# Modulation projections moved from vector/scalar accumulation to accumulating PE matmuls, with wider weight loads and a shared padded condition tile

A Trainium2 kernel in Tile, reviewed for correctness before it was run.

## The reference

~~~python
import jax, jax.numpy as jnp
from jax import lax
import numpy as np
D_MODEL = 1024
BATCH = 1
SEQ = 1024
DEPTH = 2
CTX_LEN = 256
GRID_W = 64
HEAD_DIM = 64
D_MIX = D_MODEL
D_CONV = D_MIX // 4
D_RET = D_MIX // 4
D_FNET = D_MIX // 4
D_NAT = D_MIX // 4
N_RET_HEADS = D_RET // HEAD_DIM
N_NAT_HEADS = D_NAT // HEAD_DIM
N_FNET_GROUPS = 4
FNET_GROUP = D_FNET // N_FNET_GROUPS
CHUNK = 128
WIN_H = 8
WIN_W = 16
D_FF = 2816
ROPE_BASE = 10000.0
EPS = 1e-6
NEG = -1e30
D_IN = 3 * D_CONV + 4 * D_RET + D_FNET + 3 * D_NAT
GROUP_OFFSETS = tuple(int(v) for v in np.cumsum([0, 3 * D_CONV, 4 * D_RET, D_FNET, 3 * D_NAT]))
kernel_name = 'hybrid_diffusion_block'
f32 = jnp.float32
def rmsnorm(x, g):
    xf = x.astype(f32)
    y = xf * lax.rsqrt(jnp.mean(xf * xf, -1, keepdims=True) + EPS)
    return (y * g.astype(f32)).astype(x.dtype)
def dwconv3(u, w):
    up = jnp.pad(u, ((0, 0), (1, 1), (0, 0)))
    return up[:, :-2] * w[0] + up[:, 1:-1] * w[1] + up[:, 2:] * w[2]
def axial_rope_tables(n_tok):
    t = jnp.arange(n_tok)
    row = (t // GRID_W).astype(f32)
    col = (t % GRID_W).astype(f32)
    n_freq = HEAD_DIM // 4
    inv = ROPE_BASE ** (-jnp.arange(n_freq, dtype=f32) / n_freq)
    ang = jnp.concatenate([row[:, None] * inv, col[:, None] * inv], -1)
    return jnp.cos(ang), jnp.sin(ang)
def apply_rope(x, cos, sin):
    xf = x.astype(f32)
    x1, x2 = xf[..., :HEAD_DIM // 2], xf[..., HEAD_DIM // 2:]
    cs, sn = cos[None, :, None, :], sin[None, :, None, :]
    return jnp.concatenate([x1 * cs - x2 * sn, x1 * sn + x2 * cs], -1).astype(x.dtype)
def short_conv_mix(p, w):
    u, b, cg = jnp.split(p, 3, -1)
    return b * dwconv3(cg * u, w)
def fourier_mix(p):
    bsz, n, _ = p.shape
    pg = p.astype(f32).reshape(bsz, n, N_FNET_GROUPS, FNET_GROUP)
    f = jnp.fft.fftn(pg, axes=(1, 3), norm='ortho')
    return jnp.real(f).reshape(bsz, n, D_FNET).astype(p.dtype)
def retention_chunkwise(q, k, v, log_gamma, s0):
    bsz, n_tok, nh, hd = q.shape
    n = n_tok // CHUNK
    qc = q.astype(f32).reshape(bsz, n, CHUNK, nh, hd)
    kc = k.astype(f32).reshape(bsz, n, CHUNK, nh, hd)
    vc = v.astype(f32).reshape(bsz, n, CHUNK, nh, hd)
    pos = jnp.arange(CHUNK, dtype=f32)
    diff = pos[:, None] - pos[None, :]
    lg = log_gamma.astype(f32)
    decay = jnp.where(diff >= 0, jnp.exp(lg[:, None, None] * jnp.maximum(diff, 0.0)), 0.0)
    inner = jnp.einsum('bnihd,bnjhd->bnhij', qc, kc) * decay
    y_inner = jnp.einsum('bnhij,bnjhe->bnihe', inner, vc)
    q_decay = jnp.exp(lg[:, None] * (pos + 1.0))
    k_decay = jnp.exp(lg[:, None] * (CHUNK - 1.0 - pos))
    chunk_decay = jnp.exp(lg * CHUNK)[None, :, None, None]
    kv = jnp.einsum('bnjhd,hj,bnjhe->bnhde', kc, k_decay, vc)
    def step(s, kv_n):
        return chunk_decay * s + kv_n, s
    s_final, s_prev = lax.scan(step, s0.astype(f32), jnp.moveaxis(kv, 1, 0))
    s_prev = jnp.moveaxis(s_prev, 0, 1)
    y_cross = jnp.einsum('bnihd,hi,bnhde->bnihe', qc, q_decay, s_prev)
    return (y_inner + y_cross).reshape(bsz, n_tok, nh, hd), s_final
def gated_groupnorm(y, g, dtype):
    mu = jnp.mean(y, -1, keepdims=True)
    var = jnp.mean(jnp.square(y - mu), -1, keepdims=True)
    yn = (y - mu) * lax.rsqrt(var + EPS)
    bsz, n = y.shape[0], y.shape[1]
    return (jax.nn.silu(g.astype(f32)) * yn.reshape(bsz, n, -1)).astype(dtype)
def retention_mix(px, pc, decay_param, cos, sin):
    log_gamma = -jnp.exp(decay_param.astype(f32))
    def heads(t):
        return t.reshape(t.shape[0], t.shape[1], N_RET_HEADS, HEAD_DIM)
    qx, kx, vx, gx = jnp.split(px, 4, -1)
    qc, kc, vc, gc = jnp.split(pc, 4, -1)
    qx, kx, vx = heads(qx), heads(kx), heads(vx)
    qc, kc, vc = heads(qc), heads(kc), heads(vc)
    qx = apply_rope(qx, cos, sin)
    kx = apply_rope(kx, cos, sin) * HEAD_DIM ** -0.5
    kc = kc * HEAD_DIM ** -0.5
    s0 = jnp.zeros((px.shape[0], N_RET_HEADS, HEAD_DIM, HEAD_DIM), f32)
    fl = lambda t: jnp.flip(t, 1)
    yc_f, s_f = retention_chunkwise(qc, kc, vc, log_gamma[0], s0)
    yc_b, s_b = retention_chunkwise(fl(qc), fl(kc), fl(vc), log_gamma[1], s0)
    yx_f, _ = retention_chunkwise(qx, kx, vx, log_gamma[0], s_f)
    yx_b, _ = retention_chunkwise(fl(qx), fl(kx), fl(vx), log_gamma[1], s_b)
    out_x = gated_groupnorm(yx_f + fl(yx_b), gx, px.dtype)
    out_c = gated_groupnorm(yc_f + fl(yc_b), gc, pc.dtype)
    return out_x, out_c
def nat_mix(px, pc, rpb, rows, with_ctx):
    bsz, n_tok, _ = px.shape
    nh, hd = N_NAT_HEADS, HEAD_DIM
    qx, kx, vx = [t.reshape(bsz, n_tok, nh, hd) for t in jnp.split(px, 3, -1)]
    qc, kc, vc = [t.reshape(bsz, pc.shape[1], nh, hd) for t in jnp.split(pc, 3, -1)]
    scale = hd ** -0.5
    kh = min(WIN_H, rows)
    n_cb = GRID_W // WIN_W
    span = 2 * WIN_W
    r = jnp.arange(rows)
    row_idx = jnp.clip(r - kh // 2, 0, rows - kh)[:, None] + jnp.arange(kh)
    cb = jnp.arange(n_cb)
    col_idx = jnp.clip(cb * WIN_W - WIN_W // 2, 0, GRID_W - span)[:, None] + jnp.arange(span)
    q_col = cb[:, None] * WIN_W + jnp.arange(WIN_W)
    q_col_start = jnp.clip(q_col - WIN_W // 2, 0, GRID_W - WIN_W)
    kcol = col_idx[:, None, :]
    in_win = (kcol >= q_col_start[..., None]) & (kcol < q_col_start[..., None] + WIN_W)
    drow = row_idx - r[:, None]
    dcol = jnp.clip(kcol - q_col[:, :, None] + WIN_W - 1, 0, 2 * WIN_W - 2)
    bias = rpb.astype(f32)[:, (drow + WIN_H - 1)[:, None, None, :, None], dcol[None, :, :, None, :]]
    gr = row_idx[:, None, :, None]
    gc = col_idx[None, :, None, :]
    kg = kx.reshape(bsz, rows, GRID_W, nh, hd)[:, gr, gc]
    vg = vx.reshape(bsz, rows, GRID_W, nh, hd)[:, gr, gc]
    qg = (qx * scale).reshape(bsz, rows, n_cb, WIN_W, nh, hd)
    s_loc = jnp.einsum('brcqhd,brckshd->bhrcqks', qg, kg).astype(f32) + bias
    s_loc = jnp.where(in_win[:, :, None, :], s_loc, NEG)
    s_ctx = jnp.einsum('brcqhd,bjhd->bhrcqj', qg, kc).astype(f32)
    n_loc = kh * span
    s_all = jnp.concatenate([s_loc.reshape(s_loc.shape[:5] + (n_loc,)), s_ctx], -1)
    p = jax.nn.softmax(s_all, -1).astype(px.dtype)
    p_loc = p[..., :n_loc].reshape(s_loc.shape)
    o = (jnp.einsum('bhrcqks,brckshe->brcqhe', p_loc, vg)
         + jnp.einsum('bhrcqj,bjhe->brcqhe', p[..., n_loc:], vc))
    y_x = o.reshape(bsz, n_tok, nh * hd)
    if not with_ctx:
        return y_x, None
    s_cc = jnp.einsum('bihd,bjhd->bhij', qc * scale, kc).astype(f32)
    p_cc = jax.nn.softmax(s_cc, -1).astype(pc.dtype)
    y_c = jnp.einsum('bhij,bjhe->bihe', p_cc, vc).reshape(bsz, pc.shape[1], nh * hd)
    return y_x, y_c
def hybrid_mix(px, pc, conv_w, ret_decay, nat_rpb, rows, cos, sin, with_ctx):
    o = GROUP_OFFSETS
    sl = lambda p, i: p[..., o[i]:o[i + 1]]
    ya_x = short_conv_mix(sl(px, 0), conv_w)
    yb_x, yb_c = retention_mix(sl(px, 1), sl(pc, 1), ret_decay, cos, sin)
    yc_x = fourier_mix(sl(px, 2))
    yd_x, yd_c = nat_mix(sl(px, 3), sl(pc, 3), nat_rpb, rows, with_ctx)
    y_x = jnp.concatenate([ya_x, yb_x, yc_x, yd_x], -1)
    if not with_ctx:
        return y_x, None
    y_c = jnp.concatenate([short_conv_mix(sl(pc, 0), conv_w), yb_c, fourier_mix(sl(pc, 2)), yd_c], -1)
    return y_x, y_c
def conv_ffn(h, w_up, w_conv, w_down):
    u = dwconv3(h @ w_up, w_conv)
    a, b = jnp.split(u, 2, -1)
    return (jax.nn.silu(a) * b) @ w_down
def setup_inputs(seed: int = 0) -> dict:
    key = jax.random.key(seed)
    ks = jax.random.split(key, 20)
    D = D_MODEL
    nrm = lambda k, shape, s: jax.random.normal(k, shape, f32) * s
    gain = lambda k: 1.0 + nrm(k, (DEPTH, D), 0.02)
    ret_base = jnp.log(-jnp.log1p(-(2.0 ** (-5.0 - jnp.arange(N_RET_HEADS, dtype=f32)))))
    return {
        'x': nrm(ks[0], (BATCH, SEQ, D), 1.0),
        'c': nrm(ks[1], (BATCH, D), 1.0),
        'ctx': nrm(ks[2], (BATCH, CTX_LEN, D), 1.0),
        'c_ctx': nrm(ks[3], (D,), 1.0),
        'w_mod': nrm(ks[4], (DEPTH, D, 6 * D), 0.3 * D ** -0.5),
        'b_mod': nrm(ks[5], (DEPTH, 6 * D), 0.02),
        'g_pre_mix': gain(ks[6]),
        'g_post_mix': gain(ks[7]),
        'g_pre_ffn': gain(ks[8]),
        'g_post_ffn': gain(ks[9]),
        'w_in': nrm(ks[10], (DEPTH, D, D_IN), D ** -0.5),
        'w_out': nrm(ks[11], (DEPTH, D_MIX, D), D_MIX ** -0.5),
        'conv_w': nrm(ks[12], (DEPTH, 3, D_CONV), 3 ** -0.5),
        'ret_decay': ret_base[None, None, :] + nrm(ks[13], (DEPTH, 2, N_RET_HEADS), 0.1),
        'nat_rpb': nrm(ks[14], (DEPTH, N_NAT_HEADS, 2 * WIN_H - 1, 2 * WIN_W - 1), 0.1),
        'w_up': nrm(ks[15], (DEPTH, D, 2 * D_FF), D ** -0.5),
        'ffn_conv_w': nrm(ks[16], (DEPTH, 3, 2 * D_FF), 3 ** -0.5),
        'w_down': nrm(ks[17], (DEPTH, D_FF, D), D_FF ** -0.5),
    }
def reference(x, c, ctx, c_ctx, w_mod, b_mod, g_pre_mix, g_post_mix, g_pre_ffn, g_post_ffn,
              w_in, w_out, conv_w, ret_decay, nat_rpb, w_up, ffn_conv_w, w_down):
    n_lat = x.shape[1]
    rows = n_lat // GRID_W
    cos, sin = axial_rope_tables(n_lat)
    sc_x = jax.nn.silu(c)
    sc_c = jax.nn.silu(c_ctx)
    for l in range(DEPTH):
        with_ctx = l < DEPTH - 1
        mod_x = (sc_x @ w_mod[l] + b_mod[l])[:, None, :]
        mod_c = sc_c @ w_mod[l] + b_mod[l]
        sh1_x, s1_x, g1_x, sh2_x, s2_x, g2_x = jnp.split(mod_x, 6, -1)
        sh1_c, s1_c, g1_c, sh2_c, s2_c, g2_c = jnp.split(mod_c, 6, -1)
        hx = rmsnorm(x, g_pre_mix[l]) * (1 + s1_x) + sh1_x
        hc = rmsnorm(ctx, g_pre_mix[l]) * (1 + s1_c) + sh1_c
        px = hx @ w_in[l]
        pc = hc @ w_in[l]
        yx, yc = hybrid_mix(px, pc, conv_w[l], ret_decay[l], nat_rpb[l], rows, cos, sin, with_ctx)
        x = x + g1_x * rmsnorm(yx @ w_out[l], g_post_mix[l])
        hx = rmsnorm(x, g_pre_ffn[l]) * (1 + s2_x) + sh2_x
        x = x + g2_x * rmsnorm(conv_ffn(hx, w_up[l], ffn_conv_w[l], w_down[l]), g_post_ffn[l])
        if with_ctx:
            ctx = ctx + g1_c * rmsnorm(yc @ w_out[l], g_post_mix[l])
            hc = rmsnorm(ctx, g_pre_ffn[l]) * (1 + s2_c) + sh2_c
            ctx = ctx + g2_c * rmsnorm(conv_ffn(hc, w_up[l], ffn_conv_w[l], w_down[l]), g_post_ffn[l])
    return x
_drawn_inputs = setup_inputs
def setup_inputs(seed=0):
    import zlib
    import numpy as np
    out = dict(_drawn_inputs(seed))
    spreads = {}
    factors = {'g_pre_mix': 6.5,
     'g_post_mix': 8.0,
     'g_pre_ffn': 7.691,
     'g_post_ffn': 22.081,
     'nat_rpb': 200.0,
     'c_ctx': 2.842,
     'ret_decay': 40.384}
    for name, (base, spread) in spreads.items():
        noise = np.random.default_rng([zlib.crc32(name.encode()), seed]).standard_normal(out[name].shape)
        drawn = base * np.exp(spread * noise) if base else spread * noise
        out[name] = __import__('jax').numpy.asarray(drawn.astype(out[name].dtype))
    for name, factor in factors.items():
        out[name] = (out[name] * factor).astype(out[name].dtype)
    return out
~~~

## The kernel before

This version passed the check below.

Parts that the change does not touch are left out, as marked.

~~~python
import numpy as np
from contextlib import ExitStack
import concourse.bass as bass
from concourse import mybir
F32 = mybir.dt.float32
F32R = mybir.dt.float32r
AF = mybir.ActivationFunctionType
ALU = mybir.AluOpType
AX = mybir.AxisListType.X
PSUM = bass.MemoryType.PSUM
DRAM = bass.MemoryType.DRAM
P = 128
DEPTH = 2
N = 1024
NC = 256
NT = 8
D = 1024
KT = 8
FF = 22
EPS = 1e-6
NEG = -1e30
FG = 2
LG = 4
def build(tc, d, out, dbg=None):
    nc = tc.nc
    act, dve, pool, pe, sp = nc.scalar, nc.vector, nc.gpsimd, nc.tensor, nc.sync
    dbg = dbg or {}
    class Pool:
        def __init__(self, name, **kw):
            self.st = ExitStack()
            self.p = self.st.enter_context(tc.tile_pool(name=name, reuse_waits="tile", **kw))
        def t(self, shape, tag, bufs=None, dt=F32):
            kw = {} if bufs is None else {"bufs": bufs}
            return self.p.tile(shape, dt, tag=tag, name=tag, **kw)
        def close(self):
# ... lines 36 to 40 left out
    xres = [[dram.t([P, D], f"xres{l}_{t}") for t in range(NT + 2)] for l in range(DEPTH - 1)]
    cst = Pool("cst", bufs=1, side="left")
    lay = Pool("lay", bufs=2, side="left")
    hp_ = Pool("h", bufs=1, side="left")
    wp = Pool("w", bufs=1, side="left")
    sm = Pool("sm", bufs=3, side="left")
    psg = Pool("psg", bufs=1, space=PSUM)
    cur = {}
    def psum_phase(name, **tags):
        if cur:
            if cur["tags"] == tags:
                return
            cur["pool"].close()
        cur["pool"] = Pool("ps_" + name, bufs=1, space=PSUM)
        cur["tags"] = tags
    def G():
        return psg.t([P, 512], "G", 2)
    def M1():
        return cur["pool"].t([P, 512], "M1", cur["tags"]["M1"])
    def M2():
        return cur["pool"].t([P, 1024], "M2", cur["tags"]["M2"])
    def B(tag="B"):
        return cur["pool"].t([P, 512], tag, cur["tags"][tag])
    def X():
        return cur["pool"].t([P, 512], "X", cur["tags"]["X"])
    def const(name, shape):
        t = cst.t(shape, "c_" + name)
        sp.dma_start(out=t, in_=d[name])
        return t
    ident = const("ident", [P, P])
    halfneg = cst.t([P, 4], "halfneg")
    dve.memset(halfneg, -0.5)
    sc_c = cst.t([P, KT, 2], "sc_c")
    sp.dma_start(out=sc_c, in_=d["cc"])
    act.activation(sc_c, sc_c, AF.Silu)
    hot = cst.t([P, 33], "hot")
    dve.memset(hot, 0.0)
    dve.memset(hot[:, 1:2], 1.0)
    late = {}
    def late_consts():
        late["pos"] = const("pos", [P, 4])
        late["alt"] = const("alt", [P, 2])
    def raw_tile():
        return wp.t([P, 1024], "RAW", 3)
    def weight(src, scale=1.0):
        raw = raw_tile()
        sp.dma_start(out=raw, in_=src)
        hi = wp.t([P, 1024], "WH", 4, F32R)
        lo = wp.t([P, 1024], "WL", 4, F32R)
        if scale == 1.0:
            act.copy(hi, raw)
            dve.tensor_sub(lo, raw, hi.bitcast(F32))
        else:
            act.activation(hi, raw, AF.Copy, scale=scale)
            dve.scalar_tensor_tensor(lo, raw, scale, hi.bitcast(F32), ALU.mult, ALU.subtract)
        return hi, lo
    class Mod:
        pass
    def mod_cols(l):
        m = Mod()
        m.l = l
        m.mc = lay.t([P, 6, KT, 2], "mc")
        m.par = lay.t([P, 80], "par")
        m.a1 = lay.t([P, KT, 2], "a1")
        m.a2 = lay.t([P, KT, 2], "a2")
        m.gg = lay.t([P, 2, KT, 2], "gg")
        m.fcw = lay.t([P, 2 * FF, 3], "fcw")
        m.cw = lay.t([P, 2, 3], "cw")
        m.lgb = lay.t([P, 2, 4], "lgb")
        m.cd = lay.t([P, 4], "cd")
        sp.dma_start(out=m.par, in_=d["par"][l])
        return m
    def mod_small(m):
        l = m.l
        sp.dma_start(out=m.fcw, in_=d["fcw"][l])
        sp.dma_start(out=m.cw, in_=d["cw"][l])
        rd = d["rd"][l]
        sp.dma_start(out=m.lgb, in_=bass.AP(rd.tensor, rd.offset, [[0, P], [4, 2], [1, 4]]))
        for hh in range(2):
            sp.dma_start(out=m.cd[64 * hh : 64 * hh + 64],
                         in_=bass.AP(rd.tensor, rd.offset + hh, [[0, 64], [2, 4]]))
        act.activation(m.lgb, m.lgb, AF.Exp)
        dve.tensor_scalar_mul(m.lgb, m.lgb, -1.0)
        act.activation(m.cd, m.cd, AF.Exp)
        act.activation(m.cd, m.cd, AF.Exp, scale=-128.0)
    def mod_pool(m, ts, both, acc_tile, w_tile, ahead, tmp_tile=None):
        l = m.l
        work = [(t, j, k) for t in ts for j in range(4) for k in range(KT)]
        ws = {}
        def load(i):
            if i < len(work):
                t, j, k = work[i]
                w = ws[i] = w_tile(i)
                c0 = 2048 * t + 512 * j
                sp.dma_start(out=w, in_=d["w_mod"][l, P * k : P * k + P, c0 : c0 + 512])
        for i in range(ahead):
            load(i)
        later = []
        prs = {}
        def sums(t, j, acc, ns):
            if j == 0:
                prs[t] = X()
            for s in range(ns):
                pe.matmul(prs[t][32 * j : 32 * j + 32, :], hot[:, 1 - s : 33 - s], acc[:, s], start=(s == 0), stop=(s == ns - 1))
            if j == 3:
                mr = acc_tile()[:, 0]
                act.copy(mr, prs.pop(t))
                later.append((i + 2, lambda: mod_out(m, t, mr)))
        for i in range(len(work) + 8):
            if later and (i >= later[0][0] or i >= len(work)):
                later.pop(0)[1]()
            if i >= len(work):
                if not later:
                    return
                yield
                continue
            t, j, k = work[i]
            if k == 0:
                acc = acc_tile()
            load(i + ahead)
            w = ws.pop(i)
            ns = 1 + both(t)
            for s in range(ns):
                if k == 0:
                    act.activation(acc[:, s], w, AF.Copy, scale=sc_c[:, k, s : s + 1])
                elif s and tmp_tile:
                    p = tmp_tile()
                    act.activation(p, w, AF.Copy, scale=sc_c[:, k, s : s + 1])
                    pool.tensor_add(acc[:, s], acc[:, s], p)
                else:
                    dve.scalar_tensor_tensor(acc[:, s], w, sc_c[:, k, s : s + 1], acc[:, s], ALU.mult, ALU.add)
            if k == KT - 1:
                later.append((i + 8, lambda t=t, j=j, acc=acc, ns=ns: sums(t, j, acc, ns)))
            yield
    def mod_out(m, t, mr):
        tp = X()
        for q in range(4):
            pe.transpose(tp[:, P * q : P * q + P], mr[:, P * q : P * q + P], ident)
        tpv = tp.rearrange("p (q j s) -> p q j s", q=4, j=4)
        for jh in range(2):
            s = 2 * t + jh
            for jl in range(2):
                j = 2 * jh + jl
                dve.tensor_tensor(
                    m.mc[:, s, 4 * jl : 4 * jl + 4, :], tpv[:, :, j, 0:2],
                    m.par[:, 8 * s + 4 * jl : 8 * s + 4 * jl + 4].unsqueeze(2).to_broadcast([P, 4, 2]), ALU.add)
        if t == 0:
            dve.tensor_scalar_add(m.a1, m.mc[:, 1], 1.0)
            dve.tensor_tensor(m.a1, m.a1, gpar(m, 0), ALU.mult)
        elif t == 1:
            dve.tensor_tensor(m.gg[:, 0], m.mc[:, 2], gpar(m, 1), ALU.mult)
            gate_rows(m, 0)
        else:
            dve.tensor_scalar_add(m.a2, m.mc[:, 4], 1.0)
            dve.tensor_tensor(m.a2, m.a2, gpar(m, 2), ALU.mult)
            dve.tensor_tensor(m.gg[:, 1], m.mc[:, 5], gpar(m, 3), ALU.mult)
            gate_rows(m, 1)
    def gpar(m, i):
        return m.par[:, 48 + 8 * i : 56 + 8 * i].unsqueeze(2).to_broadcast([P, KT, 2])
    def gate_rows(m, which):
        for s in range(2):
            sp.dma_start(out=grow[m.l][which, s].rearrange("(k p) -> p k", p=P), in_=m.gg[:, which, :, s])
    def gate_tile(m, which, s, dst):
        g = grow[m.l][which, s]
        sp.dma_start(out=dst, in_=bass.AP(g.tensor, g.offset, [[0, P], [1, D]]))
    def rstd_of(ss, n=1, scale=1.0 / D, tag=""):
        r = sm.t([P, 4], "rstd" + tag)
        v = sm.t([P, 4], "var" + tag)
        dve.tensor_scalar(v[:, :n], ss, scale, EPS, ALU.mult, ALU.add)
        pool.tensor_tensor(r[:, :n], v[:, :n], halfneg[:, :n], ALU.pow)
        return r
    def prenorm(x, xn, tag="p"):
# ... lines 213 to 216 left out
    def to_hk(k, xns, hi, lo, a, sh, s, tmp, pt):
        n = len(xns) * P
        for i, xn in enumerate(xns):
            pe.transpose(pt[:, P * i : P * i + P], xn[:, P * k : P * k + P], ident)
        act.activation(tmp[:, :n], pt[:, :n], AF.Identity, bias=sh[:, k, s : s + 1], scale=a[:, k, s : s + 1])
        dve.tensor_copy(hi, tmp[:, :n])
        dve.tensor_sub(lo, tmp[:, :n], hi.bitcast(F32))
    def to_h(xns, hi, lo, a, sh, s, tmp_tile, psum):
        for k in range(KT):
            to_hk(k, xns, hi(k), lo(k), a, sh, s, tmp_tile(), psum())
    def h_tiles():
        hh = [hp_.t([P, N], "H", 16, F32R) for _ in range(KT)]
        hl = [hp_.t([P, N], "H", 16, F32R) for _ in range(KT)]
        return hh, hl
    def hc_tiles():
        return hp_.t([P, KT, NC], "HC", 2, F32R), hp_.t([P, KT, NC], "HC", 2, F32R)
    class Tok:
        def __init__(self, hh=None, hl=None, ch=None, cl=None):
            self.hh, self.hl, self.ch, self.cl = hh, hl, ch, cl
        def cols(self, k, lo, tok):
# ... lines 237 to 240 left out
    LAT = [(0, 0, 512), (0, 512, 512)]
    CTX = [(1, 0, NC)]
    def project(tok, w, c, o, ks=range(KT)):
        hi, lo = w
        for k in ks:
# ... lines 246 to 248 left out
            pe.matmul(o, lo[:, wk], tok.cols(k, 0, c), start=False, stop=(k == KT - 1))
    def fmajor(tok, blk, chunks, evac, scale=1.0):
        hi, lo = weight(blk, scale)
        for ci, c in enumerate(chunks):
            pt = G()
            o = pt[:, : c[2]]
            project(tok, (hi, lo), c, o)
            evac(ci, c, o)
    def tmajor(tok, blks, width, tiles, evac, step=lambda: None):
        ws = [weight(b) for b in blks]
        per = 1024 // width
        for t in tiles:
# ... lines 261 to 263 left out
            for k in range(KT):
                hi, lo = ws[k // per]
                w = slice(width * (k % per), width * (k % per) + width)
                pe.matmul(o, tok.cols(k, 0, c), hi[:, w], start=(k == 0), stop=False)
# ... lines 268 to 271 left out
    def conv3(dst, src, w, segs):
        for a, b in segs:
            act.activation(dst[:, a:b], src[:, a:b], AF.Copy, scale=w[:, 1:2])
            dve.scalar_tensor_tensor(dst[:, a + 1 : b], src[:, a : b - 1], w[:, 0:1], dst[:, a + 1 : b], ALU.mult, ALU.add)
            dve.scalar_tensor_tensor(dst[:, a : b - 1], src[:, a + 1 : b], w[:, 2:3], dst[:, a : b - 1], ALU.mult, ALU.add)
    def fnet(l, tok, ws, pin, with_ctx, fp, step):
        alt = late["alt"]
        csg = fp.t([P, 2, P], "csg", 1)
        sp.dma_start(out=csg, in_=d["csg"])
        tabs = []
        for t in range(2):
            tab = fp.t([P, N], "tab", 2)
            sp.dma_start(out=tab, in_=d["tdft"][t])
            tabs.append(tab)
        ar = fp.t([1, 257], "ar", 1)
        sp.dma_start(out=ar, in_=d["altrow"])
# ... lines 288 to 542 left out
    def nat_v(tok, blks, vp, cp):
# ... lines 544 to 557 left out
        return v
    def nat_split(tok, pool_, name, blk, chunks, rev, scale, between=()):
        hi = [pool_.t([P, N + NC], f"{name}{i}", 1, F32R) for i in range(2)]
        lo = pool_.t([P, N + NC], f"{name}l", 1, F32R)
# ... lines 562 to 583 left out
    def nat_mix(l, hp, qs, ks, kl, v, with_ctx, np_, cp):
# ... lines 585 to 601 left out
        def softmax(i, hh):
# ... lines 603 to 616 left out
            if nb:
# ... lines 618 to 622 left out
                dve.tensor_scalar(st[:, 2:3], st[:, 0:1], st[:, 1:2], -1.0, ALU.max, ALU.mult)
                act.activation(pr[:, n : n + NC], pc[:, :NC], AF.Exp, bias=st[:, 2:3], accum_out=st[:, 4:5])
                act.activation(pr[:, :n], sl[:, :n], AF.Exp, bias=st[:, 2:3], accum_out=st[:, 3:4])
                dve.tensor_add(st[:, 5:6], st[:, 3:4], st[:, 4:5])
            else:
                dve.reduce_max(st[:, 1:2], pc[:, :NC], axis=AX)
                dve.tensor_scalar_mul(st[:, 2:3], st[:, 1:2], -1.0)
                act.activation(pr[:, 0:NC], pc[:, :NC], AF.Exp, bias=st[:, 2:3], accum_out=st[:, 5:6])
            dve.reciprocal(st[:, 6:7], st[:, 5:6])
            dve.tensor_scalar_mul(pr[:, : n + NC], pr[:, : n + NC], st[:, 6:7])
            return pr
        def turn(i, pr):
            b0, b1 = span(i)
            nb, n = b1 - b0, P * (b1 - b0)
            ptile = np_.t([P, 5, P], "pt", 3)
            if nb:
                px = B("T")
                for j in range(nb):
                    pe.transpose(px[:, P * j : P * j + P], pr[:, P * j : P * j + P], ident)
                act.copy(ptile[:, 0:nb], px[:, 0:n])
            px = B("T")
            for j in range(2):
                pe.transpose(px[:, P * j : P * j + P], pr[:, n + P * j : n + P * j + P], ident)
            dve.tensor_copy(ptile[:, nb : nb + 2], px[:, 0:NC])
            return ptile
        def values(i, pts):
            b0, b1 = span(i)
            pv = B("T")[:, 0:P]
            tiles = list(range(b0, b1)) + [8, 9]
            for j, vt in enumerate(tiles):
                for hh in range(2):
                    h = 2 * hp + hh
                    pe.matmul(pv[64 * hh : 64 * hh + 64, :], v[vt][:, 64 * h : 64 * h + 64], pts[hh][:, j, :],
                              start=(j == 0), stop=(j == len(tiles) - 1))
            if i < 8:
                act.copy(yn[:, 0:N].rearrange("p (r b c) -> p b c r", b=8, c=8)[:, i],
                         pv[:, ::-1].rearrange("p (c r) -> p c r", c=8))
            else:
                act.copy(yn[:, P * i : P * i + P], pv)
        work = [(i, hh) for i in list(range(8)) + ([8, 9] if with_ctx else []) for hh in range(2)]
        prs, pts = {}, {}
        ahead = 2
        for n0 in range(len(work) + ahead):
            if n0 < len(work):
                prs[work[n0]] = softmax(*work[n0])
            if n0 >= ahead:
                i, hh = w = work[n0 - ahead]
                pts[w] = turn(i, prs.pop(w))
                if hh == 1:
                    values(i, [pts.pop((i, 0)), pts.pop((i, 1))])
        n1 = N + (NC if with_ctx else 0)
        sp.dma_start(out=yscr[l][3][hp, :, 0:n1], in_=yn[:, 0:n1])
    def conv_group(l, m, tok, i, blks, with_ctx, cp):
# ... lines 676 to 682 left out
        def ev_u(ci, c, o):
            act.copy(u[:, sl(c)], o)
        def ev_g(ci, c, o):
            dve.tensor_mul(u[:, sl(c)], o, u[:, sl(c)])
# ... lines 687 to 696 left out
    class Prenorm:
        def __init__(self, l, m, pool, xs, tps):
            self.l, self.m, self.pool, self.xs, self.tps = l, m, pool, xs, tps
            self.hh, self.hl = h_tiles()
        def load(self, t):
            x = self.pool.t([P, D], "x", 2)
            sp.dma_start(out=x, in_=self.xs[t])
            xn = self.pool.t([P, D], "xn", 6)
            prenorm(x, xn, f"n{self.l}")
            return xn
        def tmp(self):
            return self.pool.t([P, 512], "tmp", 3)
        def lat_steps(self):
            for n0 in (0, 4):
                ns = slice(P * n0, P * n0 + 512)
                xn = []
                for t in range(n0, n0 + 4):
                    xn.append(self.load(t))
                    yield
                for k in range(KT):
                    to_hk(k, xn, self.hh[k][:, ns], self.hl[k][:, ns], self.m.a1, self.m.mc[:, 0], 0, self.tmp(), self.tps())
                    yield
        def ctx(self, xn):
            ch, cl = hc_tiles()
            to_h(xn, lambda k: ch[:, k, :], lambda k: cl[:, k, :], self.m.a1, self.m.mc[:, 0], 1, self.tmp, self.tps)
            return ch, cl
    nf = None
    for l in range(DEPTH):
        with_ctx = l < DEPTH - 1
        m = mods[l]
        tiles = [8, 9, 0, 1, 2, 3, 4, 5, 6, 7]
        psum_phase(f"a{l}", X=1, M1=1, M2=2)
        wi = d["w_in"][l]
        if l == 0:
            xs = {t: (d["x"][P * t : P * t + P] if t < NT else d["ctx"][P * (t - NT) : P * (t - NT) + P]) for t in tiles}
            nm = Pool("nm0", bufs=1, side="left")
            hh, hl = h_tiles()
            ch, cl = hc_tiles()
            tok = Tok(hh, hl, ch, cl)
            sc = nm.t([P, KT, 32], "sc")
            dve.memset(sc, 0.0)
            dve.tensor_copy(sc[:, :, 0:2], sc_c)
            par1 = nm.t([P, KT], "par1")
            dve.tensor_scalar_add(par1, m.par[:, 8:16], 1.0)
            wm, xn = {}, {}
            def load_wm(k):
                if k < KT:
                    wm[k] = nm.t([P, KT, 256], "wm", 2)
                    sp.dma_start(out=wm[k], in_=d["w_modf"][k])
            def norm_in(t):
                x = xn[t] = nm.t([P, D], "xn", 10)
                sp.dma_start(out=x, in_=xs[t])
                ss = sm.t([P, 1], "ss")
                act.activation(raw_tile(), x, AF.Square, accum_out=ss)
                r = rstd_of(ss)
                dve.tensor_scalar_mul(x, x, r[:, 0:1])
            def mod_front(k):
                if k == KT:
                    return
                load_wm(k + 1)
                pr = X()
                w = wm.pop(k)
                for kk in range(KT):
                    j = kk % 4
                    pe.matmul(pr[32 * j : 32 * j + 32, 0:256], sc[:, kk, :], w[:, kk, :], start=(kk < 4), stop=(kk >= 4))
                mr = nm.t([P, 256], "mr", 2)
                act.copy(mr, pr[:, 0:256])
                for b in range(2):
                    pe.transpose(pr[:, 256 + P * b : 384 + P * b], mr[:, P * b : P * b + P], ident)
                red = sm.t([P, 2, 2], "red")
                dve.reduce_sum(red, pr[:, 256:512].rearrange("p (b j s) -> p b s j", b=2, j=4)[:, :, 0:2], axis=AX)
                dve.tensor_scalar(m.mc[:, 0, k], red[:, 0], m.par[:, k : k + 1], None, ALU.add)
                dve.tensor_scalar(m.a1[:, k], red[:, 1], par1[:, k : k + 1], m.par[:, 48 + k : 49 + k], ALU.add, ALU.mult)
            def lat_k(k):
                if k < KT:
                    for n0 in (0, 4):
                        ns = slice(P * n0, P * n0 + 512)
                        to_hk(k, [xn[t] for t in range(n0, n0 + 4)], hh[k][:, ns], hl[k][:, ns], m.a1, m.mc[:, 0], 0,
                              nm.t([P, 512], "tmp", 3), G())
            def ctx_k(k):
                to_hk(k, [xn[8], xn[9]], ch[:, k, :], cl[:, k, :], m.a1, m.mc[:, 0], 1, nm.t([P, 512], "tmp", 3), G())
            load_wm(0)
            for t in range(4):
                norm_in(t)
            ws = [weight(wi[0]), weight(wi[1])]
            for t in range(4, 8):
                norm_in(t)
            mod_front(0)
            lat_k(0)
            for t in (8, 9):
                norm_in(t)
            mod_front(1)
            late_consts()
            mod_small(m)
            pin = [M2(), M2()]
            for k in range(KT):
                lat_k(k + 1)
                if k + 2 <= KT:
                    mod_front(k + 2)
                for mm in range(2):
                    for ci, c in enumerate(LAT):
                        project(tok, ws[mm], c, pin[mm][:, 512 * ci : 512 * ci + 512], [k])
                ctx_k(k)
            nm.close()
        else:
            xs = nf.xs
            tok = Tok(nf.hh, nf.hl)
            ws = [weight(wi[0]), weight(wi[1])]
            pin = [M2(), M2()]
            for mm in range(2):
                for ci, c in enumerate(LAT):
                    project(tok, ws[mm], c, pin[mm][:, 512 * ci : 512 * ci + 512])
            tok.ch, tok.cl = nf.ctx([nf.load(t) for t in (8, 9)])
            nf.pool.close()
        if l == 0:
            it = mod_pool(m, (1, 2), lambda t: 1, lambda: mw.t([P, 2, 512], "ma", 2), lambda i: mw.t([P, 512], "mw", 4), 3,
                          lambda: mw.t([P, 512], "mp", 2))
        else:
            it = iter(())
        def step(n):
            for _ in range(n):
                next(it, None)
        vp = Pool(f"vp{l}", bufs=1, side="left")
        rv = [vp.t([P, 4, 64], "rv", 10) for _ in range(10)]
        mw = Pool(f"mw{l}", bufs=1, side="right")
        fp = Pool(f"fp{l}", bufs=1, side="right")
        fnet(l, tok, ws, pin, with_ctx, fp, step)
        fp.close()
        rp = Pool(f"rp{l}", bufs=1, side="left")
        rest = retention(l, m, tok, [wi[i] for i in range(2, 10)], with_ctx, rv, rp, step)
        for _ in it:
            pass
        mw.close()
        kp = Pool(f"kp{l}", bufs=1, side="right")
        kk = nat_k(tok, wi[13], kp, rest)
        rp.close()
        vp.close()
        psum_phase(f"b{l}", S=4, T=2)
        qp = Pool(f"qp{l}", bufs=1, side="right")
        np_ = Pool(f"np{l}", bufs=1, side="left")
        cp = Pool(f"cp{l}", bufs=1, side="left")
        v = None
        for hp in range(2):
            if hp:
                kk = nat_k(tok, wi[15], kp)
            qs = nat_q(tok, wi[12 + 2 * hp], with_ctx, qp)
            if hp == 0:
                v = nat_v(tok, [wi[10], wi[11]], np_, cp)
            nat_mix(l, hp, qs, *kk, v, with_ctx, np_, cp)
            if hp == 1:
                qp.close()
# ... lines 848 to 851 left out
        wo = {}
        def load_wo(kk, early):
            raw = raw_tile()
            sp.dma_start(out=raw, in_=d["w_out"][l, P * kk : P * kk + P, :])
            if early:
                hi, lo = wop.t([P, N], "wo", 4, F32R), wop.t([P, N], "wo", 4, F32R)
            else:
                hi, lo = hp_.t([P, N], "H", 16, F32R), hp_.t([P, N], "H", 16, F32R)
            act.copy(hi, raw)
            dve.tensor_sub(lo, raw, hi.bitcast(F32))
            wo[kk] = (hi, lo)
        def load_y(i, conv):
            t = order[i]
            if not conv:
                p = op if i % 2 else wop
                ys[i] = p.t([P, KT, P], "yh", 1, F32R), p.t([P, KT, P], "yl", 1, F32R)
            yh, yl = ys[i]
            c = slice(0, 2) if conv else slice(2, 8)
            yt = wop.t([P, 2, P], "yc", 2) if conv else wop.t([P, 6, P], "yt", 1)
            for n, g in enumerate((0,) if conv else (1, 2, 3)):
                sp.dma_start(out=yt[:, 2 * n : 2 * n + 2],
                             in_=yscr[l][g][:, :, P * t : P * t + P].rearrange("k p n -> p k n"))
            act.copy(yh[:, c], yt)
            dve.tensor_sub(yl[:, c], yt, yh[:, c].bitcast(F32))
        order = ([8, 9] if with_ctx else []) + list(range(NT))
        for kk in korder[:2]:
            load_wo(kk, True)
        for kk in korder[2:4]:
            wo[kk] = weight(d["w_out"][l, P * kk : P * kk + P, :])
        ys = {}
        load_y(0, False)
# ... lines 883 to 886 left out
        def products(pt, i, kks):
            yh, yl = ys[i]
            for kk in kks:
                hi, lo = wo[kk]
                for ns in (slice(0, 512), slice(512, 1024)):
                    pe.matmul(pt[:, ns], yh[:, kk], hi[:, ns], start=(kk == korder[0]), stop=False)
                    pe.matmul(pt[:, ns], yh[:, kk], lo[:, ns], start=False, stop=False)
                    pe.matmul(pt[:, ns], yl[:, kk], hi[:, ns], start=False, stop=(kk == korder[-1]))
        def out_tile(t, gt, pt):
            x = op.t([P, D], "x", 2)
            sp.dma_start(out=x, in_=xs[t])
            if 4 <= t < NT:
                if t % 2 == 0:
                    xhc[0] = hp_.t([P, 2, D], "HC", 2)
                xn = xhc[0][:, t % 2]
            else:
# ... lines 903 to 905 left out
            r = rstd_of(ss)
            dve.scalar_tensor_tensor(xn, pt, r[:, 0:1], gt, ALU.mult, ALU.mult)
            dve.tensor_add(x, x, xn)
            sp.dma_start(out=xmid[l][t], in_=x)
# ... lines 910 to 915 left out
        def tmp2():
            return op.t([P, 512], "t5", 2)
        xhc = [None]
        for kk in korder[4:]:
            load_wo(kk, False)
        g, xn = None, []
        hh2, hl2 = [], []
        for k in range(KT):
            hh2.append(hp_.t([P, N], "H", 16, F32R))
            hl2.append(hp_.t([P, N], "H", 16, F32R))
        def to_h2(n0, k, ps):
            ns = slice(P * n0, P * n0 + 512)
            to_hk(k, xn[n0 : n0 + 4], hh2[k][:, ns], hl2[k][:, ns], m.a2, m.mc[:, 3], 0, tmp2(), ps)
        load_y(1, False)
        for i in range(2):
            load_y(i, True)
        pts = [M2(), M2()]
        for i in range(2):
            products(pts[i], i, korder[:6])
        for i, t in enumerate(order):
            if i > 1:
                pts.append(M2())
                products(pts[i], i, korder)
            else:
                products(pts[i], i, korder[6:])
            if i + 2 < len(order):
                load_y(i + 2, False)
                load_y(i + 2, True)
            if t == order[0] or t == 0:
                g = gate(0 if t < NT else 1)
            xt = out_tile(t, g, pts[i])
            if t < NT:
                xn.append(xt)
            if t in (5, 6):
                for k in (2 * t - 10, 2 * t - 9):
                    to_h2(0, k, G())
        for k in range(4, KT):
            to_h2(0, k, M2()[:, 0:512])
        for k in range(KT):
            to_h2(4, k, M2()[:, 0:512])
        op.close()
        wop.close()
        psum_phase(f"d{l}", X=1, M2=2, M1=1)
        if l + 1 < DEPTH:
            m2 = mods[l + 1] = mod_cols(l + 1)
            mod_small(m2)
            mp = {}
            def acc2():
                mp[0] = hp_.t([P, 4, 512], "HC", 2)
                return mp[0][:, 0:2]
            def w2(i):
                return mp[0][:, 2 + i % 2]
            it2 = mod_pool(m2, (0, 1, 2), lambda t: t == 0, acc2, w2, 0)
        else:
            it2 = iter(())
        mxs = [0]
        def mx():
            mxs[0] ^= 1
            return M1() if mxs[0] else X()
        def ctx_h2(fpool, tpool):
            for _ in it2:
                pass
            ch2, cl2 = hc_tiles()
            for i, t in enumerate((8, 9)):
                x = tpool.t([P, D], "T4", 3)
                sp.dma_start(out=x, in_=xmid[l][t])
                xn = tpool.t([P, D], "T4", 3)
                prenorm(x, xn)
                cs = slice(P * i, P * i + P)
                to_h([xn], lambda k: ch2[:, k, cs], lambda k: cl2[:, k, cs], m.a2, m.mc[:, 3], 1,
                     lambda: fpool.t([P, 128], "t1", 1), mx)
            return Tok(ch=ch2, cl=cl2)
        def up(f, tk, chunks, n, tp, g_tiles):
            parts = []
            for ab in range(2):
                u = tp.t([P, n], "T4", 3)
                w = tp.t([P, n], "T4", 3)
                def ev(ci, c, o, u=u):
                    act.copy(u[:, c[1] : c[1] + c[2]], o)
                fmajor(tk, d["w_up"][l, 2 * f + ab], chunks, ev)
                conv3(w, u, m.fcw[:, 2 * f + ab], [(0, n)])
                parts.append(w)
            a, b = parts
            act.activation(a, a, AF.Silu)
            dve.tensor_mul(b, a, b)
            gh, gl = g_tiles(f)
            act.copy(gh, b)
            dve.tensor_sub(gl, b, gh.bitcast(F32))
            return gh, gl
        def down_into(o, ns, g, w, tsl, start, stop):
            gh, gl = g
            hi, lo = w
            pe.matmul(o, gh[:, tsl], hi[:, ns], start=start, stop=False)
            pe.matmul(o, gh[:, tsl], lo[:, ns], start=False, stop=False)
            pe.matmul(o, gl[:, tsl], hi[:, ns], start=False, stop=stop)
        halves = [slice(512 * i, 512 * i + 512) for i in range(2)]
        tpool = Pool(f"ft{l}", bufs=1, side="right")
        if with_ctx:
            cpool = Pool(f"fc{l}", bufs=1, side="right")
        fpool = Pool(f"ff{l}", bufs=1, side="left")
        tk, tkc = Tok(hh2, hl2), None
        acc = [fpool.t([P, D], "acc", NT) for t in range(NT)]
        gs, fin, ahead = {}, [], {}
        spare = not with_ctx
        if spare:
            lp = Pool(f"lp{l}", bufs=1, side="right")
        def g_tiles(f):
            if spare and f > FF - LG:
                hc = hp_.t([P, 2, N], "HC", 2, F32R) if f < FF - 1 else lp.t([P, 2, N], "g", 1, F32R)
                return hc[:, 0], hc[:, 1]
            return fpool.t([P, N], "gh", 3, F32R), fpool.t([P, N], "gl", 3, F32R)
        def up_l(f):
            gs[f] = up(f, tk, LAT, N, tpool, g_tiles)
        def load_x(t):
            if t < NT:
                ahead[t] = tpool.t([P, D], "T4", 3)
                sp.dma_start(out=ahead[t], in_=xmid[l][t])
        def close(t, r):
            if t not in ahead:
                load_x(t)
            x = ahead.pop(t)
            dve.scalar_tensor_tensor(x, acc[t], r[:, 0:1], x, ALU.mult, ALU.add)
            sp.dma_start(out=xres[l][t] if l + 1 < DEPTH else out[P * t : P * t + P], in_=x)
        def end_tile(t, pt, sq, gt2):
            x = ahead[t]
            ss = sm.t([P, 4], "ss2")
            for i, h in enumerate(halves):
                dve.tensor_add(acc[t][:, h], pt[:, h], acc[t][:, h])
                act.activation(sq[:, h], acc[t][:, h], AF.Square, accum_out=ss[:, i : i + 1])
            while fin:
                close(*fin.pop(0))
            for e, h in zip((pool, dve), halves):
                e.tensor_mul(acc[t][:, h], acc[t][:, h], gt2[:, h])
            dve.tensor_add(ss[:, 2:3], ss[:, 0:1], ss[:, 1:2])
            r = rstd_of(ss[:, 2:3])
            for h in halves:
                dve.scalar_tensor_tensor(x[:, h], acc[t][:, h], r[:, 0:1], x[:, h], ALU.mult, ALU.add)
                sp.dma_start(out=out[P * t : P * t + P, h], in_=x[:, h])
        def down(fs, first, last):
# ... lines 1055 to 1061 left out
            for t in range(NT):
                if last and spare:
                    load_x(t + 1)
                pt = M2()
                for ns in halves:
                    for i, f in enumerate(fs):
                        down_into(pt[:, ns], ns, gs[f], wd[f], slice(P * t, P * t + P), i == 0, i == len(fs) - 1)
                if last and t == NT - 1 and l + 1 == DEPTH:
                    end_tile(t, pt, sq, gt2)
                    return
                if first:
                    act.copy(acc[t], pt)
                else:
                    dve.tensor_add(acc[t], pt, acc[t])
                for _ in range(2 - (t % 4 > 0)):
                    next(it2, None)
                if last:
                    ss = sm.t([P, 1], "ss")
                    act.activation(sq, acc[t], AF.Square, accum_out=ss)
                    cut = 384 if spare else 768
                    for e, c in ((pool, slice(0, cut)), (dve, slice(cut, D))):
# ... lines 1083 to 1089 left out
        DELAY = 2 if l + 1 < DEPTH else 1
# ... lines 1091 to 1151 left out
def host_layout(inputs):
# ... lines 1153 to 1162 left out
    w = f["w_in"]
    def fm(c0):
        return w[:, :, c0 : c0 + P].reshape(DEPTH, KT, P, P).transpose(0, 2, 1, 3).reshape(DEPTH, P, 1024)
    def tm(cols):
# ... lines 1167 to 1218 left out
def kernel(**inputs):
# ... lines 1220 to 1225 left out
    for name, a in lay.items():
        arrays[f"in_{name}"] = a
        d[name] = nc.dram_tensor(f"in_{name}", a.shape, mybir.dt.from_np(a.dtype), kind="ExternalInput").ap()
    out = nc.dram_tensor("out_x", (N, D), F32, kind="ExternalOutput").ap()
# ... lines 1230 to 1234 left out
~~~

## The change

The modulation vectors (`silu(c) @ w_mod`) are now computed by the tensor engine. For each 2048-column third, eight k-slices of `w_mod` are contracted against a zero-padded `[P, KT, 32]` condition tile, and four column blocks accumulate in the four 32-partition quadrants of one `X` bank. This removes the per-element ACT, DVE and Pool accumulation and the one-hot partition sums. Weight slices arrive as `[P, 2048]` loads, double-buffered through `mw` in layer 0 and through the idle `HC` slots for layer 1. The padded tile moves to the constant pool so the layer-0 front end and both later users share it.

~~~diff
--- before.py
+++ after.py
@@ -72,11 +72,11 @@
     dve.memset(halfneg, -0.5)
     sc_c = cst.t([P, KT, 2], "sc_c")
     sp.dma_start(out=sc_c, in_=d["cc"])
     act.activation(sc_c, sc_c, AF.Silu)
-    hot = cst.t([P, 33], "hot")
-    dve.memset(hot, 0.0)
-    dve.memset(hot[:, 1:2], 1.0)
+    sc32 = cst.t([P, KT, 32], "sc32")
+    dve.memset(sc32, 0.0)
+    dve.tensor_copy(sc32[:, :, 0:2], sc_c)
     late = {}
     def late_consts():
         late["pos"] = const("pos", [P, 4])
         late["alt"] = const("alt", [P, 2])
@@ -122,56 +122,37 @@
         act.activation(m.lgb, m.lgb, AF.Exp)
         dve.tensor_scalar_mul(m.lgb, m.lgb, -1.0)
         act.activation(m.cd, m.cd, AF.Exp)
         act.activation(m.cd, m.cd, AF.Exp, scale=-128.0)
-    def mod_pool(m, ts, both, acc_tile, w_tile, ahead, tmp_tile=None):
+    def mod_pool(m, ts, w_tile, r_tile, ahead):
         l = m.l
-        work = [(t, j, k) for t in ts for j in range(4) for k in range(KT)]
+        work = [(t, k) for t in ts for k in range(KT)]
         ws = {}
         def load(i):
             if i < len(work):
-                t, j, k = work[i]
-                w = ws[i] = w_tile(i)
-                c0 = 2048 * t + 512 * j
-                sp.dma_start(out=w, in_=d["w_mod"][l, P * k : P * k + P, c0 : c0 + 512])
+                t, k = work[i]
+                w = ws[i] = w_tile()
+                sp.dma_start(out=w, in_=d["w_mod"][l, P * k : P * k + P, 2048 * t : 2048 * t + 2048])
         for i in range(ahead):
             load(i)
-        later = []
-        prs = {}
-        def sums(t, j, acc, ns):
-            if j == 0:
-                prs[t] = X()
-            for s in range(ns):
-                pe.matmul(prs[t][32 * j : 32 * j + 32, :], hot[:, 1 - s : 33 - s], acc[:, s], start=(s == 0), stop=(s == ns - 1))
-            if j == 3:
-                mr = acc_tile()[:, 0]
-                act.copy(mr, prs.pop(t))
-                later.append((i + 2, lambda: mod_out(m, t, mr)))
-        for i in range(len(work) + 8):
-            if later and (i >= later[0][0] or i >= len(work)):
-                later.pop(0)[1]()
-            if i >= len(work):
-                if not later:
-                    return
-                yield
-                continue
-            t, j, k = work[i]
-            if k == 0:
-                acc = acc_tile()
+        pr = None
+        for i, (t, k) in enumerate(work):
             load(i + ahead)
             w = ws.pop(i)
-            ns = 1 + both(t)
-            for s in range(ns):
-                if k == 0:
-                    act.activation(acc[:, s], w, AF.Copy, scale=sc_c[:, k, s : s + 1])
-                elif s and tmp_tile:
-                    p = tmp_tile()
-                    act.activation(p, w, AF.Copy, scale=sc_c[:, k, s : s + 1])
-                    pool.tensor_add(acc[:, s], acc[:, s], p)
-                else:
-                    dve.scalar_tensor_tensor(acc[:, s], w, sc_c[:, k, s : s + 1], acc[:, s], ALU.mult, ALU.add)
+            if k == 0:
+                pr = X()
+            for j in range(4):
+                pe.matmul(pr[32 * j : 32 * j + 32, :], sc32[:, k, :], w[:, 512 * j : 512 * j + 512], start=(k == 0), stop=(k == KT - 1))
+            yield
             if k == KT - 1:
-                later.append((i + 8, lambda t=t, j=j, acc=acc, ns=ns: sums(t, j, acc, ns)))
+                mr = r_tile()
+                act.copy(mr, pr)
+                yield
+                yield
+                mod_out(m, t, mr)
+            else:
+                yield
+                yield
             yield
     def mod_out(m, t, mr):
         tp = X()
         for q in range(4):
@@ -732,11 +713,8 @@
             nm = Pool("nm0", bufs=1, side="left")
             hh, hl = h_tiles()
             ch, cl = hc_tiles()
             tok = Tok(hh, hl, ch, cl)
-            sc = nm.t([P, KT, 32], "sc")
-            dve.memset(sc, 0.0)
-            dve.tensor_copy(sc[:, :, 0:2], sc_c)
             par1 = nm.t([P, KT], "par1")
             dve.tensor_scalar_add(par1, m.par[:, 8:16], 1.0)
             wm, xn = {}, {}
             def load_wm(k):
@@ -757,9 +735,9 @@
                 pr = X()
                 w = wm.pop(k)
                 for kk in range(KT):
                     j = kk % 4
-                    pe.matmul(pr[32 * j : 32 * j + 32, 0:256], sc[:, kk, :], w[:, kk, :], start=(kk < 4), stop=(kk >= 4))
+                    pe.matmul(pr[32 * j : 32 * j + 32, 0:256], sc32[:, kk, :], w[:, kk, :], start=(kk < 4), stop=(kk >= 4))
                 mr = nm.t([P, 256], "mr", 2)
                 act.copy(mr, pr[:, 0:256])
                 for b in range(2):
                     pe.transpose(pr[:, 256 + P * b : 384 + P * b], mr[:, P * b : P * b + P], ident)
@@ -808,10 +786,9 @@
                     project(tok, ws[mm], c, pin[mm][:, 512 * ci : 512 * ci + 512])
             tok.ch, tok.cl = nf.ctx([nf.load(t) for t in (8, 9)])
             nf.pool.close()
         if l == 0:
-            it = mod_pool(m, (1, 2), lambda t: 1, lambda: mw.t([P, 2, 512], "ma", 2), lambda i: mw.t([P, 512], "mw", 4), 3,
-                          lambda: mw.t([P, 512], "mp", 2))
+            it = mod_pool(m, (1, 2), lambda: mw.t([P, 2048], "mw", 2), lambda: mw.t([P, 512], "ma", 1), 1)
         else:
             it = iter(())
         def step(n):
             for _ in range(n):
@@ -958,15 +935,9 @@
         psum_phase(f"d{l}", X=1, M2=2, M1=1)
         if l + 1 < DEPTH:
             m2 = mods[l + 1] = mod_cols(l + 1)
             mod_small(m2)
-            mp = {}
-            def acc2():
-                mp[0] = hp_.t([P, 4, 512], "HC", 2)
-                return mp[0][:, 0:2]
-            def w2(i):
-                return mp[0][:, 2 + i % 2]
-            it2 = mod_pool(m2, (0, 1, 2), lambda t: t == 0, acc2, w2, 0)
+            it2 = mod_pool(m2, (0, 1, 2), lambda: hp_.t([P, 2048], "HC", 2), lambda: hp_.t([P, 512], "HC", 2), 1)
         else:
             it2 = iter(())
         mxs = [0]
         def mx():
~~~

## The check

The check is the build for the chip, then a run in the instruction-level simulator with its race detector on. The run must end, and the outputs must be finite and agree with the reference within bounds. The ways it can end:

A. it passes
B. a data race: two accesses to the same memory (SBUF, PSUM or DRAM) that nothing orders, a PSUM bank conflict among them
C. a semaphore race: a wait that different increments can meet, or an increment or clear that is not ordered with a wait and can change what the wait sees
D. deadlock or hang: instructions wait on each other for ever, whether the build finds the cycle, the simulator stops, or the run times out
E. NaN or inf turns up in an output or on the way
F. wrong values: finite, but they differ from the reference by more than the check allows
G. a read of memory that was never written or still holds another tile's data, or an access out of bounds
H. the build refuses the kernel: no space, an operand or instruction that the hardware rules do not allow, or a check of the builder such as low-precision accumulation
I. the chip stops the program with an error

## The review, before the run

**PSUM accumulation in `X` (bufs=1).** `pr = X()` is taken at `k == 0`. Four matmuls per k write `pr[32 * j : 32 * j + 32, :]` with `start=(k == 0)`, so four groups are open in one bank at once.
- The Trainium skill's PSUM page limits a clearing matmul to the bank and the 32-partition quadrants it writes. Each j owns one quadrant, so no start clears a neighbour.
- `mod_front` already interleaves starts the same way (`kk < 4`, then `kk >= 4`) and passed.
- All 128 rows and 512 columns are written before `act.copy(mr, pr)`, so nothing unwritten is read.

**`X` held across yields.** `pr` now lives for 8 items of 3 yields. The old `prs[t]` lived from `sums(t, 0, ...)` to `sums(t, 3, ...)`, also about 24 yields.
- Another `X` user in between must wait for the group. The group needs only `mw` or `HC` loads and `sc32`, none of which depends on that user, so no cycle closes.
- `tp = X()` in `mod_out` follows the copy that ends `pr`.
- `mx()` in `ctx_h2` comes after `for _ in it2: pass`.

**`HC` slots (2), layer 1.** At item 7, `load(8)` comes first, so w7 and w8 fill both slots. `mr = r_tile()` is a third tile and needs w7 released.
- w7's four matmuls are already emitted and wait for nothing from `mr`.
- `load(9)` follows `mod_out`. It needs either `mr` (after its transposes) or w8 (after its matmuls) to end; neither needs w9.
- After item 23 nothing is loaded, and `hc_tiles()` follows the drain.
- The earlier `xhc` tiles end with `to_h2(4, ...)`, before the generator starts.
- Sizes agree: 2048 floats is exactly `[P, KT, NC]`.

**`mw` slots, layer 0.** There are two `[P, 2048]` slots with `ahead` 1, plus one `ma`. `load(i + 1)` needs only w(i-1), whose matmuls precede it. The `mr` for t=2 waits for the t=1 transposes. `mw.close()` follows the drain, and the lambdas first run after `mw` exists.

**Layout.** Column s of `sc32[:, k, :]` gives row `32*j + s`, the row the old `hot[:, 1 - s : 33 - s]` selected. `tpv[:, :, j, 0:2]` therefore reads the same places. Columns `2048*t + 512*j` are unchanged. Context values are now computed for every t, which is harmless.

**Counts.** Layer 0 makes 16 items, 48 yields; layer 1 makes 24 items, 72 yields. Both generators are drained explicitly, so `a1`, `a2`, `gg` and the gate rows are emitted before their readers.

**Numerics.** The operands are plain F32, as in `mod_front` and the old sums. The summation order changes.

**Matmul legality.** A 32-column stationary, a 512-column F32 moving operand and output at 0/32/64/96 is the shape the old `sums` issued.

**Least trusted: SBUF space.** `sc32` costs 1024 bytes per partition for the whole kernel; `hot` cost 132. The persistent pool therefore grows by roughly 0.9 KiB.
- Layer 0 mixing gains: `mw` plus `ma` plus `mp` was 20 KiB and is now 18 KiB, and the front end loses its own `sc`.
- The FFN gets nothing back. `H` and `HC` take 80 KiB, `w` 44 KiB, and `cst`, `lay` and `sm` about 6 KiB.
- Layer 1 adds `T4` 12, `lp` 8, `acc` 32 and `gh`/`gl` 24 KiB, about 206 of the roughly 208 KiB the skill's SBUF page leaves usable. My estimate leaves 1 to 2 KiB.
- Layer 0's `cpool` and the attention pools are not shown, so their slack cannot be closed.

Tile derives the semaphores and DRAM ordering from tile accesses, and no manual wait was touched.

Chances: A 74%, B 2%, C 1%, D 6%, E 1%, F 3%, G 2%, H 10%, I 1%.

Forecast: A

## The result

The version passed the check. It also gave the right result on a Trainium2 chip.

## Why

The run passed, so the question is which lines carry the riskiest places. No run with a part left out is shown. What follows is read from the code and agrees with the result; none of the slips named was run.

**Four open groups in one bank.** Each `pr = X()` takes a bank and stays open over eight k trips. The four matmuls of a trip write `pr[32 * j : 32 * j + 32, :]` with `start=(k == 0)`. A clearing start covers the whole bank width, but only the 32-partition quadrants that the matmul writes. Each j owns one quadrant, so the start of j=1 leaves the sum of j=0 alone. `mod_front`, which was in the passing version, opens quadrants the same way. Two blocks placed in one quadrant with separate starts would have lost partial sums. `start` set only for j=0 would have left three quadrants to old bits.

**Every row written.** The copy `act.copy(mr, pr)` reads all 128 rows. `sc32` is 32 columns wide, and `dve.memset(sc32, 0.0)` comes before the two real columns, so rows 2 to 31 of each quadrant are written as zeros. A two-column stationary tile would have left 30 rows of each quadrant unwritten under that copy. A missing memset would have fed unwritten SBUF into the matmul.

**Layout.** Column s of `sc32[:, k, :]` lands in row `32*j + s`. The old `hot[:, 1 - s : 33 - s]` put its 1 at the same local column. `mod_out` still reads `tpv[:, :, j, 0:2]`, so its indexing needs no change.

**The two `HC` slots.** The allocation order is w0, w1, ... w8, `mr`, w9. In trip 7, `load(8)` comes first, then the matmuls on w7, then `mr = r_tile()`. The holders before `mr` are w7 and w8; w7's last readers stand earlier in the code than `mr`'s write, so `mr` waits on work that does not depend on it. In trip 8, `load(9)` comes after `mod_out`, so the transposes that end `mr` also stand earlier. At the next third, w8's matmuls need the `X` slot after `tp`; `tp` ends with the adds of `mod_out`, and none of these needs w9. Had two weights been loaded ahead, w9 would have stood before `mr` in the two-slot order. Whether that still builds was not run.

**`mw` and `ma`.** With `ahead` 1 and two slots, `load(i + 1)` reuses the slot of w(i-1), whose matmuls stand in the previous trip. The single `ma` is read by the transposes of its own third before the next third writes it.

**End of the generators.** `for _ in it:` runs before `mw.close()`. `ctx_h2` drains `it2` before `hc_tiles()` and before `mx()` takes `X`.

**Precision.** `sc32` and the weights stay `F32`, as in `mod_front`. The projections that use `F32R` work with hi and lo parts; this one does not take that path.

**Space.** The build accepted the kernel. That settles that `sc32` fits, but not by how much, since several pool users are in lines left out. Those lines also hide any `X` users in `fnet` and `retention`, so the reasoning that `X` cannot close a cycle there rests on the passing build. The evidence also does not say whether the change made the kernel faster.

## On a chip

A simulator pass alone leaves open whether silicon clears the accumulation bits per quadrant in the way the four interleaved groups need. The Trainium skill's page "PSUM — Partial Sum Buffer" reports that as measured on trn2, and this version also gave the right result on a Trainium2 chip. Nothing shown tells how often the chip run was repeated.

## The review in hindsight

The forecast was right. The deciding steps were "Each j owns one quadrant, so no start clears a neighbour" and the slot count at item 7 of `HC`, where the review placed `mr` after w7's matmuls and found that nothing it waits for depends on it.

One count is wrong. The review says "8 items of 3 yields" and "Layer 0 makes 16 items, 48 yields; layer 1 makes 24 items, 72 yields". Each trip yields once after the matmuls, twice in either branch, and once at the unchanged `yield` that closes the loop body. That is four, hence 64 and 96, the lengths of the old `work` lists. `pr` is therefore held for 29 yields, from its first matmuls to the copy. Nothing hung on this, because both generators are drained explicitly.

The space estimate of 1 to 2 KiB stood under "Least trusted", and the slack of the pools not shown was marked as open; the build shows only that the kernel fits.

## What to carry to other kernels

When sums move from elementwise engines into long PSUM accumulation, list the groups open at once in a bank and check that each clearing start falls in its own 32-partition quadrant. Check that the stationary tile is wide enough, and zero-filled, so that every row the evacuation reads has been written. When weights and a result tile share one tag, write out the allocation order and confirm that each tile's slot is freed by work that stands earlier in the code. In a generator, count the yields on unchanged lines too.
